# A change to a kernel

A Trainium2 kernel in raw Bass. Each change is traced through the code before it is run; then its result is given, and at the end why.

## The inputs

From the reference program:

~~~python
D_MODEL = 1024
BATCH = 1
SEQ = 512
DEPTH = 1
RWKV_HEAD = 64
RWKV_WIDTH = D_MODEL
RWKV_HEADS = RWKV_WIDTH // RWKV_HEAD
DECAY_LORA = 64
ICLR_LORA = 64
VALUE_LORA = 32
GATE_LORA = 128
RWKV_GN_EPS = 64e-5
MAMBA_EXPAND = 2
MAMBA_INNER = MAMBA_EXPAND * D_MODEL
MAMBA_HEAD = 64
MAMBA_HEADS = MAMBA_INNER // MAMBA_HEAD
MAMBA_GROUPS = 4
MAMBA_STATE = 128
MAMBA_CONV = 4
SSD_CHUNK = 128
MAMBA_XBC = MAMBA_INNER + 2 * MAMBA_GROUPS * MAMBA_STATE
RWKV_COLS = 3 * RWKV_WIDTH + DECAY_LORA + ICLR_LORA + GATE_LORA
MAMBA_COLS = MAMBA_INNER + MAMBA_XBC + MAMBA_HEADS
GATE_COLS = 2 * D_MODEL
IN_COLS = RWKV_COLS + MAMBA_COLS + GATE_COLS
N_EXPERT_GROUPS = 4
EXPERTS_PER_GROUP = 8
N_EXPERTS = N_EXPERT_GROUPS * EXPERTS_PER_GROUP
TOP_K_INNER = 2
EXPERT_FF = D_MODEL // 2
EXPERT_BLOCK = 256
NORM_EPS = 1e-6
kernel_name = 'hybrid_rwkv7_mamba2_hmoe_block'
~~~

The reference program's inputs, by name, type and shape:

~~~text
x: float32 [1, 512, 1024]
norm1_g: float32 [1, 1024]
w_in: float32 [1, 1024, 10528]
mu_rwkv: float32 [1, 3328]
w0: float32 [1, 1024]
w_decay2: float32 [1, 64, 1024]
a0: float32 [1, 1024]
w_iclr2: float32 [1, 64, 1024]
w_gate2: float32 [1, 128, 1024]
k_k: float32 [1, 1024]
k_a: float32 [1, 1024]
r_k: float32 [1, 16, 64]
lnx_g: float32 [1, 1024]
lnx_b: float32 [1, 1024]
w_rwkv_o: float32 [1, 1024, 1024]
w_v1: float32 [0, 1024, 32]
mu_v: float32 [0, 32]
v0: float32 [0, 1024]
w_v2: float32 [0, 32, 1024]
conv_w: float32 [1, 4, 3072]
conv_b: float32 [1, 3072]
dt_bias: float32 [1, 32]
a_log: float32 [1, 32]
d_skip: float32 [1, 32]
mnorm_g: float32 [1, 2048]
w_mamba_o: float32 [1, 2048, 1024]
w_out: float32 [1, 1024, 1024]
norm2_g: float32 [1, 1024]
w_rg: float32 [1, 1024, 4]
b_rg: float32 [1, 4]
w_re: float32 [1, 1024, 32]
b_re: float32 [1, 32]
w_e1: float32 [1, 32, 1024, 512]
w_e3: float32 [1, 32, 1024, 512]
w_e2: float32 [1, 32, 512, 1024]
final_g: float32 [1024]
~~~

## The kernel

This version passes the check below. Parts that the changes do not touch are left out, as marked.

~~~python
import concourse.bass as bass
from concourse import mybir
from contextlib import ExitStack
F32 = mybir.dt.float32
I32 = mybir.dt.int32
ALU = mybir.AluOpType
ACT = mybir.ActivationFunctionType
AX = mybir.AxisListType
P = 128
D_MODEL = 1024
SEQ = 512
TILES = SEQ // P
KT = D_MODEL // P
RWKV_HEAD = 64
PAIRS = D_MODEL // P
# ... lines 16 to 18 left out
GROUPS = 4
# ... lines 20 to 33 left out
BLOCK = 64
MAX_EXTRA = 2 * SEQ // BLOCK
MAX_BLOCKS = N_EXPERTS + MAX_EXTRA
XS_ROWS = (MAX_BLOCKS + 2) * BLOCK
KAPPA = 0.6065306597126334
BIG = 1.0e30
LEVELS = 6
def hybrid_block_kernel(nc, a, out):
    ctx = ExitStack()
    with ctx:
# ... lines 44 to 47 left out
        hT_t = sb("hT", KT * SEQ)
# ... lines 49 to 51 left out
        arena = sb("arena", 26240)
        const = sb("const", 3600)
        hT = hT_t[:, :].rearrange("p (k t) -> p k t", k=KT)
# ... lines 55 to 65 left out
        ident, head_ones, ones = kc(P), kc(P), kc(P)
# ... lines 67 to 70 left out
        pair_prm = kc(PAIRS * 14)
# ... lines 72 to 75 left out
        prm = kc(14)
# ... lines 77 to 80 left out
        s_small = kc(64)
# ... lines 82 to 86 left out
        bk = [b[:, :] for b in bank]
# ... lines 88 to 106 left out
        lw_w = kr(D_MODEL)
        lw_a = kr(D_MODEL)
        lw_g = kr(D_MODEL)
        lo_wa, lo_g = kr(SEQ), kr(SEQ)
        rkv = [kr(SEQ) for _ in range(3)]
        sigw, iclr, gate = kr(SEQ), kr(SEQ), kr(SEQ)
        ccum, cc, cp = kr(SEQ), kr(SEQ), kr(SEQ)
        e_a, e_r, e_b = kr(SEQ), kr(SEQ), kr(SEQ)
        kkr, ksq, rnorm, kscale, k2, rk = kr(SEQ), kr(SEQ), kr(SEQ), kr(SEQ), kr(SEQ), kr(SEQ)
        kb, bonus = kr(SEQ), kr(SEQ)
        a_t, r_t, b_t, k_t = kr(SEQ), kr(SEQ), kr(SEQ), kr(SEQ)
        ar = kr(TILES * 4 * P).rearrange("p (j f t) -> p j f t", j=TILES, f=4)
        v_tok, b_tok, k_tok = kr(SEQ), kr(SEQ), kr(SEQ)
        x1, u_sb, fs = kr(P), kr(P), kr(P)
        st = [kr(P), kr(P)]
        r_ones = kr(P)
        lora_c = [kr(P) for _ in range(3)]
        y_c, y_sq, y_3 = kr(SEQ), kr(SEQ), kr(SEQ)
        km = taker(ymT_t)
        gb = km(TILES * 512).rearrange("p (j f t) -> p j f t", j=TILES, f=4)
        gk = km(TILES * 512).rearrange("p (j f t) -> p j f t", j=TILES, f=4)
        bm = [km(8 * P).rearrange("p (j f t) -> p j f t", j=TILES, f=2) for _ in range(2)]
        xt, gi, hi = km(8 * P), km(8 * P), kr(8 * P)
        lev8 = [m.unsqueeze(1).unsqueeze(1).broadcast_to([P, TILES, 2, P]) for m in level_mask]
        ident8 = ident.unsqueeze(1).unsqueeze(1).broadcast_to([P, TILES, 2, P])
        gi4 = gi.rearrange("p (j f t) -> p j f t", j=TILES, f=2)
# ... lines 133 to 197 left out
        (head_norm, head_act, terms, kb_rk, lorac_ready, dve_done_e, ginit_ready, x_in) = (
            sem(n) for n in "head_norm head_act terms kb_rk lorac_ready dve_done_e ginit_ready x_in".split())
        (rows_in, dtw_in, zeros_ready, xs_zeroed, idx_ready, masks_ready, sumsq_ready, ms_ready) = (
            sem(n) for n in "rows_in dtw_in zeros_ready xs_zeroed idx_ready masks_ready sumsq_ready ms_ready".split())
        (rms_ready, rstd_ready, xn_ready, norm_tr, hT_ready, rows_tr, prm_ready, lora_in) = (
            sem(n) for n in "rms_ready rstd_ready xn_ready norm_tr hT_ready rows_tr prm_ready lora_in".split())
        (lo_scaled, lo_shifted, lo_ready, dt_proj, dt_act, dt_dve, dt_tr, dt_tok_ready) = (
            sem(n) for n in "lo_scaled lo_shifted lo_ready dt_proj dt_act dt_dve dt_tr dt_tok_ready".split())
        (acs_stored, rkv_scaled, shifted, pair_prm_ready, lora_mm, lora_read, ksq_ready, norm_mm) = (
            sem(n) for n in "acs_stored rkv_scaled shifted pair_prm_ready lora_mm lora_read ksq_ready norm_mm".split())
        (nrm_ready, kscale_ready, centered, exps_ready, ar_ready, bonus_mm, bonus_ready, tok_tr) = (
            sem(n) for n in "nrm_ready kscale_ready centered exps_ready ar_ready bonus_mm bonus_ready tok_tr".split())
        (tok_ready, gram_mm, gram_ready, bm_ready, g_ready, h_ready, h_tr, xt_mm) = (
            sem(n) for n in "tok_ready gram_mm gram_ready bm_ready g_ready h_ready h_tr xt_mm".split())
        (xt_ready, g_mm, x1_mm, x1_ready, u_mm, u_ready, d_mm, s_ready) = (
            sem(n) for n in "xt_ready g_mm x1_mm x1_ready u_mm u_ready d_mm s_ready".split())
        (fs_ready, f_ready, s_zero, y_mm, pe_pair, act_pair, dve_pair, dve_step) = (
            sem(n) for n in "fs_ready f_ready s_zero y_mm pe_pair act_pair dve_pair dve_step".split())
        (pool_step, z_ready, taps_act, taps_done, xbc_ready, acs_bc_in, e_bc_ready, bt_tr) = (
            sem(n) for n in "pool_step z_ready taps_act taps_done xbc_ready acs_bc_in e_bc_ready bt_tr".split())
# ... lines 218 to 235 left out
        def chain(eng, step, base):
            count = [0]
            def link(ins):
                ins.then_inc(step, 1)
                count[0] += 1
                eng.wait_ge(step, base + count[0])
            link.count = count
            return link
        def done(eng, ins, what, value):
            ins.then_inc(what, 1)
            eng.wait_ge(what, value)
        BASE_PAIR = [1, 1, 0, 0, 0]
        BASE_GROUP = [BASE_PAIR[i] + (PAIRS if i < 3 else 0) for i in range(5)]
        BASE_MERGE = [BASE_GROUP[i] + 2 * GROUPS for i in range(5)]
# ... lines 250 to 253 left out
        def wait_pair(eng, i, c):
            eng.wait_ge(slot_done[i], c + BASE_PAIR[i] + 1)
        def wait_group(eng, t, g):
# ... lines 257 to 262 stand in the diff
        @block.sync
        def _(sp):
            for t in range(TILES):
                sp.dma_start(x_tok[:, t, :], a["x"][0, t * P:(t + 1) * P, :]).then_inc(x_in, 16)
            def row(dst, src, n):
                sp.dma_start(dst[0:n, :], src.rearrange("(n m) -> n m", m=P)).then_inc(rows_in, 16)
            row(rows[0][0:24], a["mu_rwkv"][0, 0:3 * D_MODEL], 24)
            for i, name in enumerate(["w0", "a0", "k_k", "k_a"]):
# ... lines 271 to 286 left out
            sp.dma_start(lw_g, a["w_gate2"][0]).then_inc(lora_in, 16)
            sp.dma_start(lw_w[0:DECAY_LORA], a["w_decay2"][0]).then_inc(lora_in, 16)
            sp.dma_start(lw_a[DECAY_LORA:P], a["w_iclr2"][0]).then_inc(lora_in, 16)
            for s in range(3):
                if s < 2:
                    sp.wait_ge(slot_done[s], BASE_PAIR[s])
                sp.dma_start(ring[s], w_cols(w_in, 0, s * D_MODEL)).then_inc(w_loaded[s], 16)
            with sp.Fori(1, PAIRS) as c:
                for s in range(3):
                    sp.wait_ge(slot_done[s], c + BASE_PAIR[s])
                    sp.dma_start(ring[s], w_cols(w_in, 0, c * P + s * D_MODEL)).then_inc(w_loaded[s], 16)
# ... lines 298 to 304 stand in the diff
                    s = t % 5
                    if not first or t >= 5 or s < 3:
                        sp.wait_ge(slot_done[s], g * 2 + BASE_GROUP[s] + t // 5)
                    col, step = GROUP_COLS[t]
                    sp.dma_start(ring[s], w_cols(w_in, 0, g * step + col)).then_inc(w_loaded[s], 16)
                    if t == 3:
                        if not first:
                            sp.wait_ge(m_exp, g * TILES)
                        sp.dma_start(acs_bc, acs_d[bass.ds(g * HEADS_PER_GROUP, HEADS_PER_GROUP), :].unsqueeze(0)
                                     .broadcast_to([P, HEADS_PER_GROUP, SEQ])).then_inc(acs_bc_in, 16)
            load_group(0, True)
            with sp.Fori(1, GROUPS) as g:
                load_group(g, False)
            def load_merge(j):
                for s, (name, kt0, col) in enumerate(MERGE_MATS):
                    sp.wait_ge(slot_done[s], j + BASE_MERGE[s])
                    sp.dma_start(ring[s], w_cols(a[name][0], kt0, j * P + col)).then_inc(w_loaded[s], 16)
            load_merge(0)
            sp.wait_ge(dve_group, GROUPS)
            sp.wait_ge(act_group, GROUPS)
            sp.wait_ge(yg_ready, GROUPS * TILES)
            sp.wait_ge(gn_mm, GROUPS)
            with sp.Fori(1, KT) as j:
# ... lines 328 to 369 left out
        def _(pool):
            link = chain(pool, pool_step, 0)
            nc.gpsimd.memset(zero_tile, 0.0).then_inc(zeros_ready, 1)
            nc.gpsimd.iota(idx_i[:, 0:P], pattern=[[1, P]], base=0, channel_multiplier=0).then_inc(idx_ready, 1)
            nc.gpsimd.iota(idx_i[:, P:P + 1], pattern=[[0, 1]], base=0, channel_multiplier=1).then_inc(idx_ready, 1)
            pool.wait_ge(idx_ready, 2)
            nc.gpsimd.memset(st[0], 0.0).then_inc(s_zero, 1)
            nc.gpsimd.memset(st[1], 0.0).then_inc(s_zero, 1)
# ... lines 378 to 415 stand in the diff
                        if j == 1:
                            pool.wait_ge(e_bc_ready, g + 1)
# ... lines 418 to 434 left out
            pool.wait_ge(xs_zeroed, 16 * (XS_ROWS // P))
# ... lines 436 to 477 left out
        def _(act):
# ... lines 479 to 486 left out
            for t in range(TILES):
                nc.scalar.activation(xn_tok[:, t, :], x_tok[:, t, :], ACT.Copy, scale=s_small[:, 8 + t:9 + t]).then_inc(xn_ready, 1)
            act.wait_ge(zeros_ready, 1)
            for n in range(XS_ROWS // P):
                act.dma_start(xs_d[n * P:(n + 1) * P, :], zero_tile).then_inc(xs_zeroed, 16)
            act.wait_ge(prm_ready, 1)
            for i, dst in enumerate([lo_wa, lo_g]):
                act.wait_ge(slot_done[i], 1)
                nc.scalar.activation(dst, bk[i], ACT.Copy, scale=lora_mu[:, 2 + i:3 + i]).then_inc(lo_scaled, 1)
            act.wait_ge(lo_shifted, 1)
            nc.scalar.activation(lo_wa[0:DECAY_LORA], lo_wa[0:DECAY_LORA], ACT.Tanh).then_inc(lo_ready, 1)
            act.wait_ge(lo_shifted, 2)
            nc.scalar.activation(lo_g, lo_g, ACT.Sigmoid).then_inc(lo_ready, 1)
            act.wait_ge(dt_dve, 1)
            done(act, nc.scalar.activation(dtw[1], dtw[0], ACT.Abs), dt_act, 1)
            done(act, nc.scalar.activation(dtw[2], dtw[1], ACT.Exp, scale=-1.0), dt_act, 2)
            act.wait_ge(rows_in, 16 * 16)
            nc.scalar.activation(dtp[0:MAMBA_HEADS, 2:3], dtp[0:MAMBA_HEADS, 1:2], ACT.Exp).then_inc(dt_act, 1)
            act.wait_ge(dt_dve, 2)
# ... lines 506 to 549 stand in the diff
                    nc.scalar.activation(fs, st[j % 2], ACT.Copy, scale=s_small[:, 20 + j:21 + j]).then_inc(fs_ready, 1)
                act.wait_ge(head_norm, c * 3 + 1)
# ... lines 552 to 564 stand in the diff
                    wait_group(act, t, g)
                    nc.scalar.activation(xbcT[:, t, :], bk[t % 4], ACT.Identity, scale=cprm[:, 5 * t + 3:5 * t + 4],
                                         bias=cprm[:, 5 * t + 4:5 * t + 5]).then_inc(taps_act, 1)
# ... lines 568 to 574 left out
                for m in range(4):
                    if m == 2:
                        act.wait_ge(bt_tr, g + 1)
                        nc.scalar.activation(b_tk, bk[6], ACT.Copy).then_inc(bt_tok_ready, 1)
# ... lines 579 to 650 left out
        def _(dve):
# ... lines 652 to 727 left out
            V.tensor_tensor_scan(dtw[1], not_start[0:MAMBA_HEADS], dtw[7], 0.0, ALU.mult, ALU.add).then_inc(dt_dve, 1)
            dve.wait_ge(dt_tr, 1)
# ... lines 730 to 768 stand in the diff
                for n in range(8):
                    j, of_k = n // 2, n % 2
                    dst = (gk if of_k else gb)[:, j].rearrange("p (k h) t -> p k h t", k=2)
# ... lines 772 to 783 stand in the diff
                    dve.wait_ge(x1_mm, c * 4 + j + 1)
# ... lines 785 to 793 left out
                    for h in range(2):
                        q = slice(h * RWKV_HEAD, (h + 1) * RWKV_HEAD)
                        f = s_small[q, 20 + j:21 + j]
                        dst = st[(j + 1) % 2][q, q]
                        if j == 0:
                            ins = V.tensor_scalar(dst, bk[5][q, q], f, None, ALU.mult)
                        else:
                            ins = V.scalar_tensor_tensor(dst, bk[5][q, q], f, fs[q, q], ALU.mult, ALU.add)
                        ins.then_inc(s_ready, 1)
                y8 = bk[6].rearrange("p (n v) -> p n v", v=RWKV_HEAD)
                y8s = y_c.rearrange("p (n v) -> p n v", v=RWKV_HEAD)
                mean, var = s_small[:, 32:40], s_small[:, 40:48]
                dve.wait_ge(y_mm, c * 4 + 4)
# ... lines 807 to 815 stand in the diff
                dve.wait_ge(act_pair, c + 1)
# ... lines 817 to 831 stand in the diff
                    dve.wait_ge(taps_act, g * 6 + t + 1)
                    if t == 0:
                        dve.wait_ge(cprm_ready, g + 1)
                    for k in range(1, TAPS):
                        x = xbcT[:, t, k:SEQ]
                        ins = V.scalar_tensor_tensor(x, bk[t % 4][:, 0:SEQ - k], cprm[:, 5 * t + 3 - k:5 * t + 4 - k], x,
# ... lines 838 to 848 left out
                def decays(j):
                    tj = slice(j * P, (j + 1) * P)
                    at = acs_tok[:, bass.ds(g * 8 + j * MAMBA_HEADS, 8)]
                    if j >= 2:
                        dve.wait_ge(ym_mm, g * 4 + j - 1)
                    V.tensor_tensor(te[j % 2], acs_bc[:, :, j * P + P - 1], at, ALU.subtract).then_inc(te_in, 1)
                    link(V.tensor_tensor(m_sb[j % 2], acs_bc[:, :, tj], at.unsqueeze(2).broadcast_to([P, 8, P]), ALU.subtract))
                    V.tensor_tensor(m_sb[j % 2], m_sb[j % 2], neg_tri.unsqueeze(1).broadcast_to([P, 8, P]), ALU.add
                                    ).then_inc(d_ready, 1)
                    if j < TILES - 1:
                        dve.wait_ge(te_ready, g * 4 + j + 1)
                        dve.wait_ge(xdt_ready, g * 4 + j + 1)
                        if j == 2:
                            dve.wait_ge(st_mm, g * 3 + 1)
                        V.tensor_tensor(xe[j % 2].rearrange("p (h n) -> p h n", h=8), xdt[:, j, :].rearrange("p (h n) -> p h n", h=8),
                                        te[j % 2].unsqueeze(2).broadcast_to([P, 8, RWKV_HEAD]), ALU.mult).then_inc(xe_ready, 1)
                    dve.wait_ge(m_exp, g * 4 + j + 1)
                    dve.wait_ge(cb_mm, g * 4 + j + 1)
                    V.tensor_tensor(m_sb[j % 2], m_sb[j % 2], bk[6][:, 0:P].unsqueeze(1).broadcast_to([P, 8, P]), ALU.mult
                                    ).then_inc(m_ready, 1)
# ... lines 869 to 882 left out
                def skip(j):
# ... lines 884 to 889 left out
                    for m in range(4):
                        ins = V.scalar_tensor_tensor(ym[:, m * P:(m + 1) * P], xbcT[:, m, j * P:(j + 1) * P], oprm[:, 4 + m:5 + m],
# ... lines 892 to 901 left out
                V.memset(s_small[:, 59:60], 0.0).then_inc(dve_done_e, 1)
# ... lines 903 to 906 left out
                for m in range(4):
                    ins = V.scalar_tensor_tensor(ymT_t[:, bass.ds(g * 4 * SEQ + m * SEQ, SEQ)], y_g[:, m, :], oprm[:, m:m + 1], rstd2,
                                                 ALU.mult, ALU.mult)
                ins.then_inc(dve_group, 1)
                assert link.count[0] == GROUP_STEPS
            with dve.Fori(0, GROUPS) as g:
# ... lines 913 to 919 stand in the diff
                    wait_merge(dve, 0, n)
# ... lines 921 to 923 left out
                    V.tensor_tensor(arena[:, bass.ds(SLOT + 8192 + n * SEQ, SEQ)], t_a[u], t_b[u], ALU.add).then_inc(merged_ready, 1)
# ... lines 925 to 929 left out
                V.tensor_tensor(x, x, bk[n % 4], ALU.add).then_inc(x1_done, 1)
# ... lines 931 to 937 stand in the diff
                V.scalar_tensor_tensor(h2_tok[:, t, :], x1_tok[:, t, :], sm[1][:, t:t + 1], g2_bc, ALU.mult, ALU.mult
# ... lines 939 to 1039 left out
        def _(pe):
            T = nc.tensor
            def mm(dst, lhsT, rhs, start, stop):
                return T.matmul(dst, lhsT, rhs, start=start, stop=stop, skip_group_check=True)
            def project(dst, slot, src, uses, m=P):
                pe.wait_ge(w_loaded[slot], uses)
                for k in range(KT):
                    last = mm(dst, ring[slot][:, k, 0:m], src[:, k, :], k == 0, k == KT - 1)
                last.then_inc(slot_done[slot], 1)
# ... lines 1049 to 1062 left out
            project(bk[0], 0, hT, 16)
            project(bk[1], 1, hT, 16)
            pe.wait_ge(dtw_in, 16)
            for k in range(KT):
                last = mm(bk[2][0:MAMBA_HEADS, :], dt_w[:, k, :], hT[:, k, :], k == 0, k == KT - 1)
            last.then_inc(dt_proj, 1)
            pe.wait_ge(dt_dve, 3)
            for i, src in enumerate([dtw[4], dtw[1]]):
                for j in range(TILES):
# ... lines 1072 to 1116 stand in the diff
                    for k in range(4):
                        o = q * 512 + k * P
                        last = T.transpose(bk[3 + q][:, k * P:(k + 1) * P], gi[:, o:o + P], ident)
                    last.then_inc(h_tr, 1)
                for q in range(2):
# ... lines 1122 to 1134 stand in the diff
                            o = q * 512 + k * P
                            last = mm(bk[5 + q][:, k * P:(k + 1) * P], xt[:, o:o + P], gi[:, o:o + P], k == 0, k == 3)
                        last.then_inc(g_mm, 1)
                    if lv < LEVELS:
                        for q in range(2):
                            pe.wait_ge(g_ready, c * 12 + 2 * (lv - 1) + q + 1)
                            transpose_g(q)
                pe.wait_ge(g_ready, c * 12 + 12)
                for j in range(TILES):
                    tj = slice(j * P, (j + 1) * P)
                    for h in range(2):
                        vh = slice(j * P + h * RWKV_HEAD, j * P + (h + 1) * RWKV_HEAD)
# ... lines 1147 to 1158 stand in the diff
                    pe.wait_ge(x1_ready, c * 4 + j + 1)
                    for h in range(2):
                        o = slice(h * RWKV_HEAD, (h + 1) * RWKV_HEAD)
                        last = mm(bk[4][:, o], gi4[:, j, h, :], x1[:, o], h == 0, h == 1)
                    last.then_inc(u_mm, 1)
                    pe.wait_ge(u_ready, c * 4 + j + 1)
                    if j < TILES - 1:
                        mm(bk[5][:, 0:P], b_tok[:, tj], u_sb, False, True).then_inc(d_mm, 1)
                    for h in range(2):
# ... lines 1168 to 1173 stand in the diff
                last.then_inc(pe_pair, 1)
# ... lines 1175 to 1190 stand in the diff
                    group_tile(g, t)
                pe.wait_ge(xbc_ready, g * 6 + 5)
                for j in range(TILES):
                    tj = slice(j * P, (j + 1) * P)
                    last = T.transpose(bk[6][:, tj], xbcT[:, 4, tj], ident)
                last.then_inc(bt_tr, 1)
                for j in range(TILES):
                    tj = slice(j * P, (j + 1) * P)
                    if j >= 2:
                        pe.wait_ge(xdt_ready, g * 4 + j - 1)
                    for m in range(4):
                        last = T.transpose(bk[4 + j % 2][:, m * P:(m + 1) * P], xbcT[:, m, tj], ident)
# ... lines 1203 to 1206 left out
                def scores(j):
                    if j > 0:
                        pe.wait_ge(m_ready, g * 4 + j)
                    tj = slice(j * P, (j + 1) * P)
# ... lines 1211 to 1216 left out
                def outputs(j):
# ... lines 1218 to 1223 left out
                    for h in range(8):
                        half, m = h % 2, h // 2
                        dst = bk[4 + j % 2][half * 64:half * 64 + 64, m * P:(m + 1) * P]
# ... lines 1227 to 1248 left out
                next_tile(3)
                pe.wait_ge(ysq_ready, g + 1)
# ... lines 1251 to 1261 stand in the diff
            def merge_products(jj, first):
                for u in range(2):
                    if not first:
                        pe.wait_ge(merged_ready, jj * 2 + u - 1)
                    for s in range(5):
                        uses = (jj * 2 + u + BASE_MERGE[s] + 1) * 16
                        src = [ygT, hT, hT, ymT[:, 0:KT], ymT[:, KT:2 * KT]][s]
                        pe.wait_ge(w_loaded[s], uses)
                        if first and u == 0 and s == 3:
                            pe.wait_ge(dve_group, GROUPS)
                        for k in range(KT):
                            last = mm(bk[4 * u + min(s, 3)], ring[s][:, k, :], src[:, k, :], k == 0 and s < 4, k == KT - 1 and s != 3)
# ... lines 1274 to 1325 left out
            def expert_pair(i, first, final):
                for u in range(2):
                    w = i * 2 + u
                    more = not (final and u == 1)
# ... lines 1330 to 1369 left out
~~~

## The check

Each version is built for the chip and then run in the instruction-level simulator with its race detector on. The run must end, and the outputs must be finite and agree with the reference within bounds. A version can fail by a data race, a semaphore race, a deadlock, NaN or inf, wrong values, a read of memory that it has not written, or a refusal by the build. The simulator fills memory that was never written with NaN and refuses most reads of bytes that still belong to an earlier tile.

## Change 1, to the kernel above

~~~diff
--- before.py
+++ after.py
@@ -257,6 +257,8 @@
             eng.wait_ge(slot_done[t % 5], g * 2 + BASE_GROUP[t % 5] + t // 5 + 1)
         def wait_merge(eng, s, j):
             eng.wait_ge(slot_done[s], j + BASE_MERGE[s] + 1)
+        def low_rank_count(n, i):
+            return i + 1 if isinstance(n, int) else n * 3 + i
         GRAM_BANKS = [7, 4, 5, 3]
         E_W1, E_W3, E_W2 = a["w_e1"][0], a["w_e3"][0], a["w_e2"][0]
         block = ctx.enter_context(nc.Block())
@@ -298,7 +300,7 @@
             sp.wait_ge(dve_pair, PAIRS)
             sp.wait_ge(act_pair, PAIRS)
             sp.wait_ge(pe_pair, PAIRS)
-            sp.wait_ge(bm_ready, PAIRS * 7)
+            sp.wait_ge(bm_ready, PAIRS * LEVELS)
             sp.wait_ge(acs_stored, 16)
             def load_group(g, first):
                 for t in range(10):
@@ -378,38 +380,43 @@
             pool.wait_ge(s_zero, 2)
             link(nc.gpsimd.memset(lw_w[DECAY_LORA:P], 0.0))
             link(nc.gpsimd.memset(lw_a[0:DECAY_LORA], 0.0))
-            def pair(c):
-                pool.wait_ge(xs_zeroed, 16 * (XS_ROWS // P))
-                pool.wait_ge(dt_tok_ready, 1)
-                pool.wait_ge(acs_stored, 16)
-                pool.wait_ge(lora_in, 48)
-                pool.wait_ge(pool_step, 2)
-                for i, lw in enumerate([lw_w, lw_a, lw_g]):
-                    nc.gpsimd.tensor_copy(lora_c[i], lw[:, bass.ds(c * P, P)]).then_inc(lorac_ready, 1)
-                pool.wait_ge(lora_read, c * 3 + 2)
-                pool.wait_ge(terms, c * 6 + 2)
+            def low_rank_columns(i, n):
+                nc.gpsimd.tensor_copy(lora_c[i], [lw_w, lw_a, lw_g][i][:, bass.ds(n * P, P)]).then_inc(lorac_ready, 1)
+            def products(n):
+                pool.wait_ge(terms, n * 6 + 1)
+                nc.gpsimd.tensor_tensor(rk, rkv[0], k2, ALU.mult).then_inc(kb_rk, 1)
+                pool.wait_ge(terms, n * 6 + 2)
                 nc.gpsimd.tensor_tensor(kb, kkr, iclr, ALU.mult).then_inc(kb_rk, 1)
-                pool.wait_ge(terms, c * 6 + 1)
-                nc.gpsimd.tensor_tensor(rk, rkv[0], k2, ALU.mult).then_inc(kb_rk, 1)
+            def pair(c, more):
                 pool.wait_ge(terms, c * 6 + 4)
                 for f, src in enumerate([a_t, r_t]):
                     for h in range(2):
                         own = head_ones[:, h * RWKV_HEAD:h * RWKV_HEAD + 1]
                         nc.gpsimd.tensor_tensor(ar[:, :, 2 * f + h, :], src.rearrange("p (j t) -> p j t", j=TILES),
                                                 own.unsqueeze(2).broadcast_to([P, TILES, P]), ALU.mult).then_inc(ar_ready, 1)
-                pool.wait_ge(gram_ready, c * 8 + 8)
+                low_rank_columns(2, c)
+                pool.wait_ge(ginit_ready, c + 1)
                 m4 = gb[:, :, 0:2, :]
-                done(pool, nc.gpsimd.tensor_tensor(bm[0], m4, lev8[0], ALU.mult), bm_ready, c * 7 + 1)
-                done(pool, nc.gpsimd.tensor_tensor(gi4, bm[0], ident8, ALU.add), ginit_ready, c + 1)
                 for lv in range(1, LEVELS + 1):
                     if lv >= 3:
                         pool.wait_ge(xt_mm, c * 12 + 2 * (lv - 2))
                     nc.gpsimd.tensor_tensor(bm[lv % 2], m4, lev8[lv], ALU.mult).then_inc(bm_ready, 1)
-            with pool.Fori(0, PAIRS) as c:
-                pair(c)
-                pool.wait_ge(dve_pair, c + 1)
-                pool.wait_ge(act_pair, c + 1)
-                pool.wait_ge(pe_pair, c + 1)
+                    if more and lv == 2:
+                        low_rank_columns(0, c + 1)
+                        low_rank_columns(1, c + 1)
+                if more:
+                    products(c + 1)
+            pool.wait_ge(xs_zeroed, 16 * (XS_ROWS // P))
+            pool.wait_ge(dt_tok_ready, 1)
+            pool.wait_ge(acs_stored, 16)
+            pool.wait_ge(lora_in, 48)
+            pool.wait_ge(pool_step, 2)
+            low_rank_columns(0, 0)
+            low_rank_columns(1, 0)
+            products(0)
+            with pool.Fori(0, PAIRS - 1) as c:
+                pair(c, True)
+            pair(PAIRS - 1, False)
             def group(g):
                 for j in range(TILES):
                     if j > 0:
@@ -506,44 +513,44 @@
             nc.scalar.activation(dtw[4], dtw[3], ACT.Ln).then_inc(dt_act, 1)
             act.wait_ge(dt_dve, 3)
             act.dma_start(acs_d, dtw[1]).then_inc(acs_stored, 16)
-            def pair(c):
-                act.wait_ge(pair_prm_ready, c * 2 + 1)
-                act.wait_ge(lo_ready, 2)
-                act.wait_ge(dt_tok_ready, 1)
-                act.wait_ge(acs_stored, 16)
-                for i in range(3):
-                    wait_pair(act, i, c)
-                    nc.scalar.activation(rkv[i], bk[i], ACT.Copy, scale=prm[:, 10 + i:11 + i]).then_inc(rkv_scaled, 1)
-                for i, (dst, func, col) in enumerate([(sigw, ACT.Sigmoid, 3), (iclr, ACT.Sigmoid, 4), (gate, ACT.Copy, None)]):
-                    act.wait_ge(lora_mm, c * 3 + i + 1)
-                    bias = prm[:, col:col + 1] if col else 0.0
-                    nc.scalar.activation(dst, bk[3 + i], func, bias=bias).then_inc(lora_read, 1)
-                act.wait_ge(shifted, c * 3 + 2)
+            def scale(i, n):
+                wait_pair(act, i, n)
+                nc.scalar.activation(rkv[i], bk[i], ACT.Copy, scale=prm[:, 10 + i:11 + i]).then_inc(rkv_scaled, 1)
+            def scale_rk(n):
+                act.wait_ge(pair_prm_ready, n * 2 + 1)
+                scale(0, n)
+                scale(1, n)
+            def decay_gate(n):
+                act.wait_ge(lora_mm, low_rank_count(n, 0))
+                nc.scalar.activation(sigw, bk[7], ACT.Sigmoid, bias=prm[:, 3:4]).then_inc(lora_read, 1)
+            def rate_and_squares(n):
+                act.wait_ge(lora_mm, low_rank_count(n, 1))
+                nc.scalar.activation(iclr, bk[0], ACT.Sigmoid, bias=prm[:, 4:5]).then_inc(lora_read, 1)
+                act.wait_ge(shifted, n * 3 + 2)
                 nc.scalar.activation(ksq, rkv[1], ACT.Square, scale=prm[:, 5:6]).then_inc(ksq_ready, 1)
                 nc.scalar.activation(kkr, rkv[1], ACT.Copy, scale=prm[:, 5:6]).then_inc(ksq_ready, 1)
-                act.wait_ge(lora_read, c * 3 + 2)
+                act.wait_ge(lora_read, low_rank_count(n, 1))
                 nc.scalar.activation(kscale, iclr, ACT.Identity, scale=prm[:, 6:7], bias=prm[:, 13:14]).then_inc(kscale_ready, 1)
-                act.wait_ge(norm_mm, c + 1)
-                nc.scalar.activation(rnorm, bk[3], ACT.Sqrt).then_inc(nrm_ready, 1)
-                act.wait_ge(centered, c + 1)
+            def norms(n):
+                act.wait_ge(norm_mm, n + 1)
+                nc.scalar.activation(rnorm, bk[7], ACT.Sqrt).then_inc(nrm_ready, 1)
+            def decays(n):
+                act.wait_ge(centered, n + 1)
                 nc.scalar.activation(e_a, cp, ACT.Exp, scale=-KAPPA).then_inc(exps_ready, 1)
                 nc.scalar.activation(e_b, cc, ACT.Exp, scale=KAPPA).then_inc(exps_ready, 1)
                 nc.scalar.activation(e_r, cc, ACT.Exp, scale=-KAPPA).then_inc(exps_ready, 1)
                 nc.scalar.activation(s_small[:, 16:20], ccum[:, RWKV_HEAD - 1::P], ACT.Exp, scale=-KAPPA).then_inc(exps_ready, 1)
-                for i, (dst, b) in enumerate([(v_tok, 4), (b_tok, 5), (k_tok, 3)]):
+            def pair(c, more):
+                scale(2, c)
+                for i, (dst, b) in enumerate([(b_tok, 5), (k_tok, 3), (v_tok, 4)]):
                     act.wait_ge(tok_tr, c * 3 + i + 1)
                     nc.scalar.activation(dst, bk[b], ACT.Copy).then_inc(tok_ready, 1)
-                for q in range(2):
-                    act.wait_ge(h_tr, c * 12 + q + 1)
-                    nc.scalar.activation(hi[:, q * 512:(q + 1) * 512], bk[3 + q], ACT.Copy).then_inc(h_ready, 1)
                 for lv in range(1, LEVELS + 1):
                     for q in range(2):
                         act.wait_ge(xt_mm, c * 12 + 2 * (lv - 1) + q + 1)
                         nc.scalar.activation(xt[:, q * 512:(q + 1) * 512], bk[3 + q], ACT.Copy).then_inc(xt_ready, 1)
-                    if lv < LEVELS:
-                        for q in range(2):
-                            act.wait_ge(h_tr, c * 12 + 2 * lv + q + 1)
-                            nc.scalar.activation(hi[:, q * 512:(q + 1) * 512], bk[3 + q], ACT.Copy).then_inc(h_ready, 1)
+                    if more and lv < LEVELS:
+                        [scale_rk, decay_gate, rate_and_squares, norms, decays][lv - 1](c + 1)
                 act.wait_ge(f_ready, c + 1)
                 for j in range(1, TILES - 1):
                     act.wait_ge(s_ready, c * 6 + 2 * j)
@@ -552,13 +559,19 @@
                 nc.scalar.activation(y_sq, y_c, ACT.Square).then_inc(head_act, 1)
                 act.wait_ge(head_norm, c * 3 + 2)
                 nc.scalar.activation(s_small[:, 40:48], s_small[:, 40:48], ACT.Sqrt).then_inc(head_act, 1)
+                act.wait_ge(lora_mm, c * 3 + (5 if more else 3))
+                nc.scalar.activation(gate, bk[3], ACT.Copy).then_inc(lora_read, 1)
                 act.wait_ge(pe_pair, c + 1)
-                nc.scalar.activation(y_3, bk[7], ACT.Identity, scale=prm[:, 8:9], bias=prm[:, 9:10]).then_inc(act_pair, 1)
-            with act.Fori(0, PAIRS) as c:
-                pair(c)
-                act.wait_ge(dve_pair, c + 1)
-                act.wait_ge(bm_ready, c * 7 + 7)
-                act.wait_ge(pe_pair, c + 1)
+                nc.scalar.activation(y_3, bk[7], ACT.Identity, scale=s_small[:, 50:51], bias=s_small[:, 51:52]).then_inc(act_pair, 1)
+            act.wait_ge(lo_ready, 2)
+            act.wait_ge(dt_tok_ready, 1)
+            act.wait_ge(acs_stored, 16)
+            for step in [scale_rk, decay_gate, rate_and_squares, norms, decays]:
+                step(0)
+            with act.Fori(0, PAIRS - 1) as c:
+                pair(c, True)
+            pair(PAIRS - 1, False)
+            act.wait_ge(dve_pair, PAIRS)
             def group(g):
                 act.wait_ge(cprm_ready, g + 1)
                 for t in range(6):
@@ -730,39 +743,47 @@
             link(V.tensor_copy(dt_tok, bk[3][:, 0:P]))
             V.tensor_copy(acs_tok, bk[3][:, P:2 * P]).then_inc(dt_tok_ready, 1)
             dve.wait_ge(dt_tok_ready, 1)
-            steps = link.count[0]
-            PAIR_STEPS, GROUP_STEPS, MERGE_STEPS = 9, 20, 4
-            def pair(c):
-                link = chain(dve, dve_step, c * PAIR_STEPS + steps)
-                dve.wait_ge(acs_stored, 16)
-                done(dve, V.tensor_copy(prm, pair_prm[:, bass.ds(c * 14, 14)]), pair_prm_ready, c * 2 + 1)
+            GROUP_STEPS, MERGE_STEPS = 20, 4
+            def parameters(n, link):
+                done(dve, V.tensor_copy(prm, pair_prm[:, bass.ds(n * 14, 14)]), pair_prm_ready, n * 2 + 1)
                 V.tensor_scalar(r_ones, head_ones, prm[:, 7:8], None, ALU.mult).then_inc(pair_prm_ready, 1)
-                for i in range(3):
-                    dve.wait_ge(rkv_scaled, c * 3 + i + 1)
-                    V.scalar_tensor_tensor(rkv[i][:, 1:SEQ], bk[i][:, 0:SEQ - 1], prm[:, i:i + 1], rkv[i][:, 1:SEQ],
-                                           ALU.mult, ALU.add).then_inc(shifted, 1)
-                dve.wait_ge(lora_read, c * 3 + 1)
+            def shift(i, n):
+                dve.wait_ge(rkv_scaled, n * 3 + i + 1)
+                V.scalar_tensor_tensor(rkv[i][:, 1:SEQ], bk[i][:, 0:SEQ - 1], prm[:, i:i + 1], rkv[i][:, 1:SEQ],
+                                       ALU.mult, ALU.add).then_inc(shifted, 1)
+            def shift_rk(n, link):
+                shift(0, n)
+                shift(1, n)
+            def exponents(n, link):
+                dve.wait_ge(lora_read, low_rank_count(n, 0))
                 link(V.tensor_tensor_scan(ccum, not_start, sigw, 0.0, ALU.mult, ALU.add))
                 link(V.tensor_tensor(cc.rearrange("p (j t) -> p j t", j=TILES), ccum.rearrange("p (j t) -> p j t", j=TILES),
                                      ccum[:, RWKV_HEAD - 1::P].unsqueeze(2).broadcast_to([P, TILES, P]), ALU.subtract))
                 V.tensor_tensor(cp, cc, sigw, ALU.subtract).then_inc(centered, 1)
-                dve.wait_ge(kscale_ready, c + 1)
-                dve.wait_ge(shifted, c * 3 + 3)
+            def scaled_k(n, link):
+                dve.wait_ge(kscale_ready, n + 1)
                 V.tensor_tensor(k2, rkv[1], kscale, ALU.mult).then_inc(terms, 1)
-                dve.wait_ge(nrm_ready, c + 1)
+            def unit_kk(n, link):
+                dve.wait_ge(nrm_ready, n + 1)
                 link(V.tensor_scalar(rnorm, rnorm, 1e-12, None, ALU.max))
                 link(V.reciprocal(rnorm, rnorm))
-                done(dve, V.tensor_tensor(kkr, kkr, rnorm, ALU.mult), terms, c * 6 + 2)
-                dve.wait_ge(exps_ready, c * 4 + 1)
+                done(dve, V.tensor_tensor(kkr, kkr, rnorm, ALU.mult), terms, n * 6 + 2)
+            def decayed_ar(n):
+                dve.wait_ge(exps_ready, n * 4 + 1)
                 V.scalar_tensor_tensor(a_t, kkr, -1.0, e_a, ALU.mult, ALU.mult).then_inc(terms, 1)
-                dve.wait_ge(exps_ready, c * 4 + 3)
+                dve.wait_ge(exps_ready, n * 4 + 3)
                 V.tensor_tensor(r_t, rkv[0], e_r, ALU.mult).then_inc(terms, 1)
-                dve.wait_ge(kb_rk, c * 2 + 1)
+            def decayed_bk(n):
+                dve.wait_ge(kb_rk, n * 2 + 2)
                 V.tensor_tensor(b_t, kb, e_b, ALU.mult).then_inc(terms, 1)
-                dve.wait_ge(terms, c * 6 + 1)
                 V.tensor_tensor(k_t, k2, e_b, ALU.mult).then_inc(terms, 1)
+            def pair(c, base, more):
+                link = chain(dve, dve_step, base)
+                shift(2, c)
+                link(V.tensor_copy(s_small[:, 50:52], prm[:, 8:10]))
                 dve.wait_ge(exps_ready, c * 4 + 4)
                 V.tensor_tensor(s_small[:, 20:23], e_r[:, P - 1:3 * P:P], s_small[:, 17:20], ALU.mult).then_inc(f_ready, 1)
+                dve.wait_ge(shifted, c * 3 + 3)
                 dve.wait_ge(bonus_mm, c + 1)
                 V.tensor_tensor(bonus, bk[6], rkv[2], ALU.mult).then_inc(bonus_ready, 1)
                 t4 = tri2.rearrange("p (k t) -> p k t", k=2).unsqueeze(2).broadcast_to([P, 2, 2, P])
@@ -772,12 +793,26 @@
                     dve.wait_ge(gram_mm, c * 8 + n + 1)
                     V.tensor_tensor(dst, bk[GRAM_BANKS[n % 4]].rearrange("p (k h t) -> p k h t", k=2, h=2), t4, ALU.mult
                                     ).then_inc(gram_ready, 1)
-                dve.wait_ge(ginit_ready, c + 1)
+                dve.wait_ge(gram_ready, c * 8 + 8)
+                link(V.tensor_tensor(bm[0], gb[:, :, 0:2, :], lev8[0], ALU.mult))
+                done(dve, V.tensor_tensor(gi4, bm[0], ident8, ALU.add), ginit_ready, c + 1)
+                def copy_h(lv):
+                    for q in range(2):
+                        dve.wait_ge(h_tr, c * 12 + 2 * lv + q + 1)
+                        V.tensor_copy(hi[:, q * 512:(q + 1) * 512], bk[3 + q]).then_inc(h_ready, 1)
+                copy_h(0)
+                if more:
+                    parameters(c + 1, link)
                 for lv in range(1, LEVELS + 1):
                     for q in range(2):
                         dve.wait_ge(g_mm, c * 12 + 2 * (lv - 1) + q + 1)
                         V.tensor_tensor(gi[:, q * 512:(q + 1) * 512], gi[:, q * 512:(q + 1) * 512], bk[5 + q], ALU.add
                                         ).then_inc(g_ready, 1)
+                    if lv < LEVELS:
+                        copy_h(lv)
+                        if more:
+                            [shift_rk, None, exponents, scaled_k, unit_kk][lv - 1] and \
+                                [shift_rk, None, exponents, scaled_k, unit_kk][lv - 1](c + 1, link)
                 dve.wait_ge(f_ready, c + 1)
                 dve.wait_ge(s_zero, 2)
                 for j in range(TILES):
@@ -807,9 +842,13 @@
                 link(V.tensor_reduce(mean, y8, AX.X, ALU.add))
                 link(V.tensor_scalar(mean, mean, 1.0 / RWKV_HEAD, None, ALU.mult))
                 V.tensor_tensor(y8s, y8, mean.unsqueeze(2).broadcast_to([P, 8, RWKV_HEAD]), ALU.subtract).then_inc(head_norm, 1)
+                if more:
+                    decayed_ar(c + 1)
                 dve.wait_ge(head_act, c * 2 + 1)
                 link(V.tensor_reduce(var, y_sq.rearrange("p (n v) -> p n v", v=RWKV_HEAD), AX.X, ALU.add))
                 V.tensor_scalar(var, var, 1.0 / RWKV_HEAD, 64e-5, ALU.mult, ALU.add).then_inc(head_norm, 1)
+                if more:
+                    decayed_bk(c + 1)
                 dve.wait_ge(head_act, c * 2 + 2)
                 link(V.reciprocal(var, var))
                 done(dve, V.tensor_tensor(y8s, y8s, var.unsqueeze(2).broadcast_to([P, 8, RWKV_HEAD]), ALU.mult), head_norm, c * 3 + 3)
@@ -817,15 +856,20 @@
                 dve.wait_ge(bonus_ready, c + 1)
                 link(V.tensor_tensor(y_3, y_3, bonus, ALU.add))
                 V.tensor_tensor(ygT_t[:, bass.ds(c * SEQ, SEQ)], y_3, gate, ALU.mult).then_inc(dve_pair, 1)
-                assert link.count[0] == PAIR_STEPS
-            with dve.Fori(0, PAIRS) as c:
-                pair(c)
-                dve.wait_ge(dve_pair, c + 1)
-                dve.wait_ge(act_pair, c + 1)
-                dve.wait_ge(bm_ready, c * 7 + 7)
-                dve.wait_ge(pe_pair, c + 1)
+                return link.count[0]
+            dve.wait_ge(acs_stored, 16)
+            for step in [parameters, shift_rk, exponents, scaled_k, unit_kk]:
+                step(0, link)
+            decayed_ar(0)
+            decayed_bk(0)
+            steps = link.count[0]
+            PAIR_STEPS = 11
+            with dve.Fori(0, PAIRS - 1) as c:
+                assert pair(c, c * PAIR_STEPS + steps, True) == PAIR_STEPS
+            steps += (PAIRS - 1) * PAIR_STEPS
+            steps += pair(PAIRS - 1, steps, False)
             def group(g):
-                link = chain(dve, dve_step, g * GROUP_STEPS + steps + PAIRS * PAIR_STEPS)
+                link = chain(dve, dve_step, g * GROUP_STEPS + steps)
                 link(V.tensor_copy(oprm, out_prm[:, bass.ds(g * 8, 8)]))
                 V.tensor_copy(cprm, conv_prm[:, bass.ds(g * 30, 30)]).then_inc(cprm_ready, 1)
                 for t in range(6):
@@ -913,7 +957,7 @@
                 group(g)
                 dve.wait_ge(dve_group, g + 1)
             with dve.Fori(0, KT // 2) as jj:
-                link = chain(dve, dve_step, jj * MERGE_STEPS + steps + PAIRS * PAIR_STEPS + GROUPS * GROUP_STEPS)
+                link = chain(dve, dve_step, jj * MERGE_STEPS + steps + GROUPS * GROUP_STEPS)
                 for u in range(2):
                     n = jj * 2 + u
                     dve.wait_ge(sig_ready, n * 2 + 2)
@@ -931,7 +975,7 @@
             dve.wait_ge(sumsq_ready, 2 * TILES)
             V.tensor_scalar(sm[1], sm[0], 1.0 / D_MODEL, 1e-6, ALU.mult, ALU.add).then_inc(ms_ready, 1)
             dve.wait_ge(rms_ready, 2)
-            lk = chain(dve, dve_step, steps + PAIRS * PAIR_STEPS + GROUPS * GROUP_STEPS + KT // 2 * MERGE_STEPS)
+            lk = chain(dve, dve_step, steps + GROUPS * GROUP_STEPS + KT // 2 * MERGE_STEPS)
             lk(V.reciprocal(sm[1], sm[1]))
             dve.wait_ge(router_in, 16 * 6)
             for t in range(TILES):
@@ -1072,45 +1116,46 @@
                     o = i * P + j * MAMBA_HEADS
                     last = T.transpose(bk[3][:, o:o + MAMBA_HEADS], src[:, j * P:(j + 1) * P], ident[0:MAMBA_HEADS, 0:MAMBA_HEADS])
             last.then_inc(dt_tr, 1)
+            def group_tile(g, t):
+                project(bk[t % 4], t % 5, hT, (g * 2 + BASE_GROUP[t % 5] + t // 5 + 1) * 16)
+            def next_projection(c, i, more):
+                if more:
+                    project(bk[i], i, hT, (c + 2 + BASE_PAIR[i]) * 16)
+                else:
+                    group_tile(0, i)
+            def decay_lora(n):
+                mm(bk[7], lora_c[0], lo_wa, True, True).then_inc(lora_mm, 1)
+            def rate_lora(n):
+                pe.wait_ge(shifted, n * 3 + 1)
+                mm(bk[0], lora_c[1], lo_wa, True, True).then_inc(lora_mm, 1)
+            def kk_norm(n):
+                pe.wait_ge(ksq_ready, n * 2 + 1)
+                pe.wait_ge(lora_read, low_rank_count(n, 0))
+                mm(bk[7], head_ones, ksq, True, True).then_inc(norm_mm, 1)
             def pair(c, more):
-                pe.wait_ge(lorac_ready, c * 3 + 3)
-                pe.wait_ge(lo_ready, 2)
-                for i, src in enumerate([lo_wa, lo_wa, lo_g]):
-                    mm(bk[3 + i], lora_c[i], src, True, True).then_inc(lora_mm, 1)
-                if more:
-                    pe.wait_ge(shifted, c * 3 + 1)
-                    project(bk[0], 0, hT, (c + 2 + BASE_PAIR[0]) * 16)
-                pe.wait_ge(ksq_ready, c * 2 + 1)
-                pe.wait_ge(lora_read, c * 3 + 1)
-                mm(bk[3], head_ones, ksq, True, True).then_inc(norm_mm, 1)
-                if more:
-                    for i in (1, 2):
-                        pe.wait_ge(shifted, c * 3 + 1 + i)
-                        project(bk[i], i, hT, (c + 2 + BASE_PAIR[i]) * 16)
-                pe.wait_ge(kb_rk, c * 2 + 2)
-                pe.wait_ge(pair_prm_ready, c * 2 + 2)
-                mm(bk[6], r_ones, rk, True, True).then_inc(bonus_mm, 1)
-                for i, (src, b) in enumerate([(rkv[2], 4), (b_t, 5), (k_t, 3)]):
-                    if i == 0:
-                        pe.wait_ge(shifted, c * 3 + 3)
-                        pe.wait_ge(lora_read, c * 3 + 3)
-                    elif i == 1:
-                        pe.wait_ge(terms, c * 6 + 5)
-                    else:
-                        pe.wait_ge(terms, c * 6 + 6)
-                        pe.wait_ge(nrm_ready, c + 1)
+                def token_major(src, b):
                     for j in range(TILES):
                         last = T.transpose(bk[b][:, j * P:(j + 1) * P], src[:, j * P:(j + 1) * P], ident)
                     last.then_inc(tok_tr, 1)
+                pe.wait_ge(lora_read, c * 3 + 2)
+                pe.wait_ge(terms, c * 6 + 6)
+                token_major(b_t, 5)
+                token_major(k_t, 3)
+                next_projection(c, 0, more)
+                pe.wait_ge(shifted, c * 3 + 3)
+                token_major(rkv[2], 4)
+                pe.wait_ge(kb_rk, c * 2 + 1)
+                pe.wait_ge(pair_prm_ready, c * 2 + 2)
+                mm(bk[6], r_ones, rk, True, True).then_inc(bonus_mm, 1)
                 pe.wait_ge(ar_ready, c * 4 + 4)
+                pe.wait_ge(tok_ready, c * 3 + 3)
                 for n in range(8):
                     j, of_k = n // 2, n % 2
-                    if n == 1:
-                        pe.wait_ge(tok_ready, c * 3 + 3)
                     if n >= 4:
                         pe.wait_ge(gram_ready, c * 8 + n - 3)
                     mm(bk[GRAM_BANKS[n % 4]], (k_t if of_k else b_t)[:, j * P:(j + 1) * P],
                        ar[:, j].rearrange("p f t -> p (f t)"), True, True).then_inc(gram_mm, 1)
+                next_projection(c, 1, more)
                 pe.wait_ge(gram_ready, c * 8 + 8)
                 pe.wait_ge(ginit_ready, c + 1)
                 def transpose_g(q):
@@ -1122,13 +1167,21 @@
                     transpose_g(q)
                 pe.wait_ge(bonus_ready, c + 1)
                 for lv in range(1, LEVELS + 1):
-                    pe.wait_ge(bm_ready, c * 7 + lv + 1)
+                    pe.wait_ge(bm_ready, c * LEVELS + lv)
                     for q in range(2):
                         pe.wait_ge(h_ready, c * 12 + 2 * (lv - 1) + q + 1)
                         for k in range(4):
                             b_blk = bm[lv % 2][:, 2 * q + k // 2, k % 2, :]
                             last = mm(bk[3 + q][:, k * P:(k + 1) * P], b_blk, hi[:, q * 512 + k * P:q * 512 + (k + 1) * P], k == 0, k == 3)
                         last.then_inc(xt_mm, 1)
+                    if more:
+                        if lv == 2:
+                            pe.wait_ge(lorac_ready, c * 3 + 5)
+                            decay_lora(c + 1)
+                        elif lv == 3:
+                            rate_lora(c + 1)
+                        elif lv == 4:
+                            kk_norm(c + 1)
                     for q in range(2):
                         pe.wait_ge(xt_ready, c * 12 + 2 * (lv - 1) + q + 1)
                         for k in range(4):
@@ -1147,12 +1200,16 @@
                         last = mm(bk[3][:, h * RWKV_HEAD:(h + 1) * RWKV_HEAD], gk[:, j, h, :], v_tok[:, vh], h == 0, h == 1 and j == 0)
                     if j > 0:
                         pe.wait_ge(s_ready, c * 6 + 2 * j)
-                        last = mm(bk[3][:, 0:P], a_t[:, tj], st[j % 2], False, True)
+                        for h in range(2):
+                            o = slice(h * RWKV_HEAD, (h + 1) * RWKV_HEAD)
+                            last = mm(bk[3][:, o], ar[:, j, h, :], st[j % 2][:, o], False, h == 1)
                     last.then_inc(x1_mm, 1)
                     if j < TILES - 1:
                         mm(bk[5][:, 0:P], k_tok[:, tj], v_tok[:, tj], True, False)
-                    if j > 0:
-                        mm(bk[6][:, tj], r_t[:, tj], st[j % 2], True, False)
+                    for h in range(2):
+                        vh = slice(j * P + h * RWKV_HEAD, j * P + (h + 1) * RWKV_HEAD)
+                        if j > 0:
+                            mm(bk[6][:, vh], ar[:, j, 2 + h, :], st[j % 2][:, h * RWKV_HEAD:(h + 1) * RWKV_HEAD], h == 0, False)
                     for h in range(2):
                         vh = slice(j * P + h * RWKV_HEAD, j * P + (h + 1) * RWKV_HEAD)
                         mm(bk[6][:, vh], gk[:, j, 2 + h, :], v_tok[:, vh], j == 0 and h == 0, False)
@@ -1168,6 +1225,11 @@
                         o = slice(h * RWKV_HEAD, (h + 1) * RWKV_HEAD)
                         last = mm(bk[6][:, j * P + h * RWKV_HEAD:j * P + (h + 1) * RWKV_HEAD], gb[:, j, 2 + h, :], u_sb[:, o], False, True)
                     last.then_inc(y_mm, 1)
+                pe.wait_ge(lorac_ready, c * 3 + 3)
+                mm(bk[3], lora_c[2], lo_g, True, True).then_inc(lora_mm, 1)
+                next_projection(c, 2, more)
+                if more:
+                    pe.wait_ge(nrm_ready, c + 2)
                 pe.wait_ge(head_norm, c * 3 + 3)
                 for j in range(TILES):
                     last = T.transpose(bk[7][:, j * P:(j + 1) * P], y_c[:, j * P:(j + 1) * P], ident)
@@ -1175,16 +1237,17 @@
             pe.wait_ge(lo_shifted, 2)
             pe.wait_ge(dt_dve, 1)
             pe.wait_ge(dt_tok_ready, 1)
-            for i in range(3):
+            for i in range(2):
                 project(bk[i], i, hT, (1 + BASE_PAIR[i]) * 16)
+            pe.wait_ge(lorac_ready, 2)
+            pe.wait_ge(lo_ready, 2)
+            decay_lora(0)
+            rate_lora(0)
+            kk_norm(0)
+            project(bk[2], 2, hT, (1 + BASE_PAIR[2]) * 16)
             with pe.Fori(0, PAIRS - 1) as c:
                 pair(c, True)
-                pe.wait_ge(dve_pair, c + 1)
-                pe.wait_ge(act_pair, c + 1)
-                pe.wait_ge(bm_ready, c * 7 + 7)
             pair(PAIRS - 1, False)
-            def group_tile(g, t):
-                project(bk[t % 4], t % 5, hT, (g * 2 + BASE_GROUP[t % 5] + t // 5 + 1) * 16)
             def group(g, more):
                 for t in range(4, 8):
                     pe.wait_ge(taps_done, g * 6 + t - 3)
@@ -1251,11 +1314,8 @@
                 for m in range(4):
                     last = mm(bk[6], ones, ysq2[:, m * SEQ:(m + 1) * SEQ], m == 0, m == 3)
                 last.then_inc(gn_mm, 1)
-            pe.wait_ge(dve_pair, PAIRS)
-            pe.wait_ge(act_pair, PAIRS)
-            pe.wait_ge(bm_ready, PAIRS * 7)
-            for t in range(4):
-                group_tile(0, t)
+            pe.wait_ge(lora_read, PAIRS * 3)
+            group_tile(0, 3)
             with pe.Fori(0, GROUPS - 1) as g:
                 group(g, True)
             group(GROUPS - 1, False)
~~~

### Trace

**Step 1. Hunks in order.**
- `low_rank_count`: a count helper, `i + 1` for an int `n`, else `n * 3 + i`.
- sync: the `bm_ready` total becomes `PAIRS * LEVELS`; the `dve_pair`, `act_pair` and `pe_pair` waits stay.
- Pool: `lora_c`, `kb` and `rk` move one pair ahead; `bm[0]` and `gi4` leave for the vector engine; the end-of-pair waits go.
- ACT: scale, sigmoids, norms and exps of pair c+1 go between the levels of pair c; the `hi` copies leave; `gate` goes last; `y_3` takes scale and bias from `s_small[:, 50:52]`.
- DVE: same split, with `copy_h`, `bm[0]` and `gi4` added; `dve_step` bases are recomputed.
- PE: low-rank results go to bk 7, 0 and 3; `next_projection` sits inside the pair; state products use `ar`; the pair barriers go.
- PE tail: only `group_tile(0, 3)` remains after the pairs.

**Step 2. Do the low-rank counts agree?**
PE increments `lora_mm` at `decay_lora(0)` = 1 and `rate_lora(0)` = 2. Pair 0 then gives decay(1) = 3, rate(1) = 4, gate(0) = 5. `low_rank_count(c + 1, 0)` at c=0 gives 3 and with i=1 gives 4; the gate wait `c * 3 + 5` gives 5. A middle trip, c=3: 2 + 9 = 11 so far, then 12, 13, 14, matching 4*3, 4*3+1 and 3*3+5. Last pair: 2 + 21 = 23, then gate = 24 = 7*3+3. ACT increments `lora_read` in the same order, ending at 24 = `PAIRS * 3`. Pool's `lorac_ready` runs 2, then 3, 4, 5, meeting `c * 3 + 3` and `c * 3 + 5`. All counts agree.

**Step 3. Shift and term counts.**
`rkv_scaled` goes scale0(0)=1, scale1(0)=2, scale2(0)=3, scale0(1)=4; `shift(i, n)` waits `n * 3 + i + 1`, which matches. `terms` per n is k2, kkr, a_t, r_t, b_t, k_t, so `n * 6 + 1` to `n * 6 + 6` hold. `kb_rk` now has rk first and kb second; PE's bonus waits `c * 2 + 1` and DVE's `b_t` waits `n * 2 + 2`. Correct.

**Step 4. DVE steps.**
In a full pair the links are: copy to 50:52, bm[0], ccum, cc, max, reciprocal, mean twice, var reduce, var reciprocal, y_3+bonus. That is 11, equal to `PAIR_STEPS`. The last pair adds its own returned count.

**Step 5. Is bk 7 reused before it is read?**
`decay_lora(c + 1)` at level 2 follows `gram_ready, c * 8 + 8`, which covers the gram reads. `kk_norm` waits for ACT's sigmoid. The `y_c` transposes wait `nrm_ready, c + 2`. In pair c+1 the first gram waits `tok_ready, c * 3 + 3`, which ACT posts after its `y_3` read in its FIFO queue. Those waits close bk 7.

**Step 6. bk 0 and bk 3.**
`rate_lora(n)` waits `shifted, n * 3 + 1`, so the DVE and ACT reads of bk 0 are over. The next projection into bk 0 follows `lora_read, c * 3 + 2`, at c=1 equal to 5, which includes rate(1) = 4 and gate(0) = 5. The same wait protects bk 3 before `token_major(k_t, 3)`.

**Step 7. SBUF written a pair ahead.**
`prm` for c+1 is written after `copy_h(0)`; ACT's last use for c, `scale(2, c)`, is ahead of `shift(2, c)`, which waits for it, and `prm[8:10]` was copied out. `r_ones` follows DVE's `bonus_mm` wait. ACT's `kkr` for c+1 overwrites what Pool's `kb` read; DVE passed `kb_rk, n * 2 + 2` before going on. `ar` for c+1 follows `r_t`, after DVE's `y_mm, c * 4 + 4`, hence after PE's last `ar` read. These are ordered.

**Step 8. Is `lora_c[2]` protected from Pool?**
Reader: `mm(bk[3], lora_c[2], lo_g, True, True)`, on PE after the last `y_mm`. Next writer: `low_rank_columns(2, c)` in Pool's next pair, behind `pool.wait_ge(terms, c * 6 + 4)`. For c=1 that is `terms` >= 10, DVE's `decayed_ar(1)`, which saw pair 0's `y_mm` = 4 but nothing about the gate product issued after it. `lora_mm` = 5 is awaited only by ACT, and not on the way to `terms` 10. The removed `pool.wait_ge(pe_pair, c + 1)` used to order this. The write is therefore unordered against PE's read, although in time it comes behind five DVE operations and four Pool products, while the gate product follows `y_mm` at once. This is a real possible race; whether it is reported depends on how the detector orders accesses.

**Step 9. Where do the last pair's projections get their weights?**
Within the loop, `next_projection(0, 0, True)` waits `(0 + 2 + 1) * 16` = 48 on `w_loaded[0]`: low-rank load, pair 0, pair 1. The sync loop issues pair 1's load after `slot_done[0]` >= 2. Good. At c=6 it needs (6+2+1)*16 = 144, the ninth load, which is pair 7's and the last of that loop.

In `pair(PAIRS - 1, False)` the branch is `group_tile(0, i)`. With t=0, `project` waits for `BASE_GROUP[0] + 1` = 1 + 8 + 0 + 1 = 10 loads, `w_loaded[0]` >= 160. The tenth load is `load_group(0, True)` at t=0, on sync. Before it sync runs, in order:

`sp.wait_ge(dve_pair, PAIRS)`, `sp.wait_ge(act_pair, PAIRS)`, `sp.wait_ge(pe_pair, PAIRS)`.

`pe_pair` gets one increment per pair, from `last.then_inc(pe_pair, 1)` after the final `y_c` transposes. In pair 7 that stands after `next_projection(c, 0, more)`. So PE halts with `pe_pair` = 7, waiting for 160 on `w_loaded[0]`, which stands at 144; sync waits for 8.

**Step 10. Can another load satisfy 160?**
Slot 0's loads add up to 1 + 8 before the group phase, as `BASE_PAIR[0] = 1` and the sync loop say; `load_group` itself waits `slot_done[0]` >= 9, all nine uses finished. A tenth earlier load would contradict those counts. Nor can sync's first two waits pass: with PE stopped after `token_major(k_t, 3)`, pair 7 has no `v_tok` transpose, no bonus and no grams, so DVE stops at `bonus_mm` >= 8 and ACT at its third `tok_tr`. `dve_pair` and `act_pair` stay at 7. The cycle is closed on every schedule.

**Step 11. Remaining places.**
The state products now use masked `ar[:, j, h]` with 64-column halves of `st`; with block-diagonal `st` this equals the old product. The y start flag is at h=0, once per bank for each j>0. At that start, columns of earlier j in bk 6 are already complete, so clearing their bits loses no sum. `hi`, now copied by DVE from PSUM to SBUF, is legal and gated by `h_tr`; GpSimd still touches no PSUM. No wrong value appears here.

**Step 12. Weighing.**
The certain fault is the cycle at pair 7: PE waits on group 0's weights inside the pair whose end sync awaits before loading them. The `lora_c[2]` overwrite, from pair 1 on, is possible and could be reported earlier by a strict detector, but its distance in time is large. The forecast is that the run stops in a deadlock, with a reported data race as the second candidate.

Verdict before the run: it deadlocks (chance of passing: 3 in 100).

### Result

The version failed with a data race.

~~~text
RaceCondition: Single-core race (core 0)
WRITE(arena) without proper synchronization with prior op READ(arena) which is PE instruction #330, but this WRITE is only synchronized with PE instructions through #329.
Prior Instruction I-3129 :  PE Matmult wait:S[lorac_ready]>=R[PE_tmp_2763] out=[dt.float32@bank3_set:[[512, 128], [1, 512]]] in=[dt.float32@arena_set+3584:[[26240, 128], [1, 512]], dt.float32@arena_set+20992:[[26240, 128], [1, 128]]] start_tensor_calc=True stop_tensor_calc=True tile_size=(128, 128) tile_position=(0, 0)  update:S[lora_mm]++1
Current Instruction I-419 :  PL TensorCopy out=[dt.float32@arena_set+20992:[[26240, 128], [1, 128]]] in=[dt.float32@arena_set:R[Pool_tmp_426][[26240, 128], [1, 128]]]  update:S[lorac_ready]++1
~~~

## Trying a fix

Step 8 found this: I-419, Pool's copy to `arena_set+20992`, is `lora_c[2]`; I-3129, PE #330, is the gate product. Pool must wait for `lora_mm`. Step 9's cycle needs group 0's first three loads before sync's pair-end waits; Pool's group likely lost its `dve_pair` barrier.

~~~diff
--- before.py
+++ after.py
@@ -298,11 +298,12 @@
                     sp.wait_ge(slot_done[s], c + BASE_PAIR[s])
                     sp.dma_start(ring[s], w_cols(w_in, 0, c * P + s * D_MODEL)).then_inc(w_loaded[s], 16)
-            sp.wait_ge(dve_pair, PAIRS)
-            sp.wait_ge(act_pair, PAIRS)
-            sp.wait_ge(pe_pair, PAIRS)
-            sp.wait_ge(bm_ready, PAIRS * LEVELS)
-            sp.wait_ge(acs_stored, 16)
             def load_group(g, first):
                 for t in range(10):
+                    if first and t == 3:
+                        sp.wait_ge(dve_pair, PAIRS)
+                        sp.wait_ge(act_pair, PAIRS)
+                        sp.wait_ge(pe_pair, PAIRS)
+                        sp.wait_ge(bm_ready, PAIRS * LEVELS)
+                        sp.wait_ge(acs_stored, 16)
                     s = t % 5
                     if not first or t >= 5 or s < 3:
@@ -395,4 +396,5 @@
                         nc.gpsimd.tensor_tensor(ar[:, :, 2 * f + h, :], src.rearrange("p (j t) -> p j t", j=TILES),
                                                 own.unsqueeze(2).broadcast_to([P, TILES, P]), ALU.mult).then_inc(ar_ready, 1)
+                pool.wait_ge(lora_mm, c * 3 + 2)
                 low_rank_columns(2, c)
                 pool.wait_ge(ginit_ready, c + 1)
@@ -418,4 +420,5 @@
                 pair(c, True)
             pair(PAIRS - 1, False)
+            pool.wait_ge(dve_pair, PAIRS)
             def group(g):
                 for j in range(TILES):
~~~

The count `c * 3 + 2` is 2 at pair 0, 5 at pair 1 and 23 at pair 7, so it includes the previous gate product and nothing later. Slots 0 to 2 are reloaded behind `slot_done` 9, 9 and 8, all reached in pair 6, so pair 7 can finish; slot 3 and `acs_bc` keep the old waits. The remaining risk is a hidden race in left-out lines. Chance of passing: 77 in 100.

The patched version passed the check.

The pass confirms the three hunks together, not on a chip. The `lora_mm` wait and the earlier loads cure race and cycle. "Pool must wait for `lora_mm`" is too strong: placing the copy after `ginit_ready, c + 1` also orders it. The cycle did not strictly need the earlier loads either: issuing group 0's first three products after the last pair, as before the change, would also break it. At pair 0 the count 2 includes no gate product. The `dve_pair` wait rests on a guess about left-out group lines and was not tested alone, so the run does not show that it is needed.

## Why change 1 failed

The rule comes from the message: an overwrite by another engine must be ordered by waits after the earlier read. Before the change the gate product stood at the start of the pair, so Pool's `gram_ready` wait in the same pair already covered it, and so did `pool.wait_ge(pe_pair, c + 1)`. The change moved the product to the end of the pair and deleted the end-of-pair waits, so no wait of Pool's before the next copy covered it. The Trainium skill's architecture page also says that engines synchronise only through semaphores. Whether a chip would be harmed is unclear: the gate product directly follows `y_mm`, while the copy comes several DVE and Pool operations later.

The trace in hindsight. Step 8 found the exact pair of accesses and the missing wait. Its close left open what the printed waits decide: "whether it is reported depends on how the detector orders accesses", and step 12 set the fault second because "its distance in time is large". Elapsed time was taken as a defence without a wait behind it. The printed waits leave the same gap on every schedule, so the race is certain for a detector that follows semaphores. Pair 1 also comes long before pair 7, where the deadlock lies, so the race is met first even though the deadlock is equally certain.

The deadlock of steps 9 and 10 recounts correctly, but the failing run stopped before it. The patched version lacks it: sync issues the loads of tiles 0 to 2 before the waits that need pair 7 to end. The counts in steps 2 to 4 hold. Step 1 is too broad where it says that `lora_c` moves one pair ahead: that holds for `lora_c[0]` and `lora_c[1]`, while `lora_c[2]`, the buffer of the race, is still copied in its own pair by `low_rank_columns(2, c)`. It is too broad on ACT's scaling as well: `scale(2, c)` stays at the start of its own pair.

To carry over. When waits are removed so that a producer runs ahead, or a reader is moved later, check for every reused buffer that a wait covers its last reader's own instruction, or, for a compute reader, a later compute one in that engine's order, and not only the one before it. Then rank the faults by the loop trip at which each is met, giving distance in time no weight against the race detector.
